# A change to a kernel

A Trainium2 kernel in raw Bass. Each change is traced through the code before it is run; then its result is given, and at the end why.

## The inputs

From the reference program:

~~~python
D_MODEL = 2048
BATCH = 1
SEQ = 512
DEPTH = 2
DEC_BATCH = 8
DEC_SEQ = 4
PAST_LEN = 2048
PAGE_SIZE = 128
N_HEADS = 8
HEAD_DIM = 128
N_KV_HEADS = 2
ATT_W = N_HEADS * HEAD_DIM
KV_W = N_KV_HEADS * HEAD_DIM
N_IDX_HEADS = 16
IDX_DIM = 64
TOPK_MAX = 256
CONV_W = D_MODEL // 2
CONV_K = 31
ROPE_THETA = 500000.0
QBLOCK = 128
EPS = 1e-6
IN_WIDTHS = (ATT_W, KV_W, KV_W, N_IDX_HEADS * IDX_DIM, IDX_DIM, N_IDX_HEADS, ATT_W, 2 * CONV_W, CONV_W, 2 * D_MODEL)
N_IN = sum(IN_WIDTHS)
kernel_name = 'dsa_conformer_gated_hybrid_step'
F32 = jnp.float32
_drawn_inputs = setup_inputs
def setup_inputs(seed: int = 0) -> dict:
    key = jax.random.key(seed)
    ks = jax.random.split(key, 24)
    n_pages = PAST_LEN // PAGE_SIZE
    n_phys = (DEC_BATCH * n_pages * 5) // 4
    nrm = jax.random.normal
    page_table = jax.random.permutation(ks[8], n_phys)[:DEC_BATCH * n_pages].reshape(DEC_BATCH, n_pages).astype(jnp.int32)
    return {
        'x_prompt': nrm(ks[0], (BATCH, SEQ, D_MODEL), F32),
        'x_sample': nrm(ks[1], (DEC_BATCH, DEC_SEQ, D_MODEL), F32),
        'c_prompt': nrm(ks[2], (BATCH, D_MODEL), F32),
        'c_sample': nrm(ks[3], (DEC_BATCH, D_MODEL), F32),
        'cache_k': nrm(ks[4], (DEPTH, n_phys, PAGE_SIZE, N_KV_HEADS, HEAD_DIM), F32),
        'cache_v': nrm(ks[5], (DEPTH, n_phys, PAGE_SIZE, N_KV_HEADS, HEAD_DIM), F32),
        'cache_kidx': nrm(ks[6], (DEPTH, n_phys, PAGE_SIZE, IDX_DIM), F32),
        'state_conv': 0.5 * nrm(ks[7], (DEPTH, DEC_BATCH, CONV_K - 1, CONV_W), F32),
        'page_table': page_table,
        'norm_g': 1.0 + 0.02 * nrm(ks[9], (DEPTH, D_MODEL), F32),
        'w_ada': 0.5 * D_MODEL ** -0.5 * nrm(ks[10], (DEPTH, D_MODEL, 3 * D_MODEL), F32),
        'b_ada': 0.01 * nrm(ks[11], (DEPTH, 3 * D_MODEL), F32),
        'w_in': D_MODEL ** -0.5 * nrm(ks[12], (DEPTH, D_MODEL, N_IN), F32),
        'q_norm_g': 1.0 + 0.02 * nrm(ks[13], (DEPTH, HEAD_DIM), F32),
        'k_norm_g': 1.0 + 0.02 * nrm(ks[14], (DEPTH, HEAD_DIM), F32),
        'idx_k_norm_g': 1.0 + 0.02 * nrm(ks[15], (DEPTH, IDX_DIM), F32),
        'conv_w': CONV_K ** -0.5 * nrm(ks[16], (DEPTH, CONV_K, CONV_W), F32),
        'conv_b': 0.01 * nrm(ks[17], (DEPTH, CONV_W), F32),
        'conv_ln_g': 1.0 + 0.02 * nrm(ks[18], (DEPTH, CONV_W), F32),
        'conv_ln_b': 0.01 * nrm(ks[19], (DEPTH, CONV_W), F32),
        'w_attn_out': ATT_W ** -0.5 * nrm(ks[20], (DEPTH, ATT_W, D_MODEL), F32),
        'w_conv_out': CONV_W ** -0.5 * nrm(ks[21], (DEPTH, CONV_W, D_MODEL), F32),
        'w_out': D_MODEL ** -0.5 * nrm(ks[22], (DEPTH, D_MODEL, D_MODEL), F32),
    }
def setup_inputs(seed=0):
    import zlib
    import numpy as np
    out = dict(_drawn_inputs(seed))
    spreads = {}
    factors = {'cache_k': 4.664,
     'cache_v': 3.641,
     'cache_kidx': 3.973,
     'norm_g': 2.694,
     'b_ada': 3.951,
     'q_norm_g': 8.0,
     'k_norm_g': 2.905,
     'idx_k_norm_g': 2.765,
     'conv_b': 8.0,
     'conv_ln_g': 8.0,
     'conv_ln_b': 8.0}
    for name, (base, spread) in spreads.items():
        noise = np.random.default_rng([zlib.crc32(name.encode()), seed]).standard_normal(out[name].shape)
        drawn = base * np.exp(spread * noise) if base else spread * noise
        out[name] = __import__('jax').numpy.asarray(drawn.astype(out[name].dtype))
    for name, factor in factors.items():
        out[name] = (out[name] * factor).astype(out[name].dtype)
    return out
~~~

## The kernel

This version passes the check below. Parts that the changes do not touch are left out, as marked.

~~~python
from contextlib import ExitStack
import concourse.bass as bass
from concourse import mybir
F32 = mybir.dt.float32
F32R = mybir.dt.float32r
I32 = mybir.dt.int32
ACT = mybir.ActivationFunctionType
ALU = mybir.AluOpType
AX_X = mybir.AxisListType.X
ds = bass.ds
P = 128
DEPTH, DM, SEQ, SEQS, STEPS = 2, 2048, 512, 8, 4
NS = SEQS * STEPS
TOK = SEQ + NS
HALF = TOK // 2
KT = DM // P
PAST, PAGE = 2048, 128
PAGES = PAST // PAGE
NKEY = PAST + STEPS
HEADS, HD, KVH, IH, ID = 8, 128, 2, 16, 64
GROUP = HEADS // KVH
ATT, KVW, CW_, TAPS = HEADS * HD, KVH * HD, DM // 2, 31
HIST = TAPS - 1
TOPK_P = min(256, SEQ // 4)
TOPK_S = min(256, NKEY // 4)
# ... lines 26 to 29 left out
CT_ = CW_ // P
# ... lines 31 to 42 left out
G_GLU, G_MERGE, G_GA, G_GC = 35, 43, 59, 63
N_GROUPS = 83
R_NORM, R_BADA, R_QG, R_KG, R_IG, R_CB, R_LG, R_LB, N_PAR = 0, 16, 64, 65, 66, 67, 75, 83, 91
# ... lines 46 to 90 left out
def trunk_kernel(nc, x_prompt, x_sample, c_prompt, c_sample, cache_k, cache_v, cache_kidx, state_conv, page_table,
# ... lines 92 to 95 left out
    with ExitStack() as ctx:
# ... lines 97 to 100 left out
        gate_spill = nc.dram_tensor("gate_spill", [P, 2 * KT, TOK], F32).ap()
# ... lines 102 to 113 left out
        act_hi = sb("act_hi", [P, KT, TOK], F32R)
        act_lo = sb("act_lo", [P, KT, TOK], F32R)
# ... lines 116 to 119 left out
        x_t = sb("x_t", [P, KT * TOK])
        d_t = sb("d_t", [P, 8, TOK])
        stg = sb("stg", [P, 8 * TOK])
# ... lines 123 to 133 left out
        par = sb("par", [P, N_PAR])
        cw = sb("cw", [P, CT_, TAPS])
        pages = sb("pages", [1, SEQS * PAGES], I32)
        top8 = sb("top8", [P, 8])
# ... lines 138 to 147 left out
        def slot(i):
            return stg[:, i * TOK:(i + 1) * TOK]
        def samp(ap):
            return ap.rearrange("p (b t) -> p b t", t=STEPS)
        x_v = x_t[:, :].rearrange("p (k n) -> p k n", k=KT)
        X8 = 8 * TOK
        def xtile(k):
            return x_t[:, ds(k * TOK, TOK)] if not isinstance(k, int) else x_t[:, k * TOK:(k + 1) * TOK]
        NPR = P * (1 + 2 + 3 + 4)
        qoff = [0, P, 3 * P, 6 * P]
        work_p = x_t[:, 0:NPR]
        work_s = x_t[0:NS, NPR:NPR + NKEY]
        attn_o = x_v[:, 0:8, :]
        bias_p = x_t[:, X8:X8 + NPR]
        bias_s = x_t[0:NS, X8 + NPR:X8 + NPR + NKEY]
        state_rows = x_t[0:120, NPR + NKEY:NPR + NKEY + 512].rearrange("p (s h n) -> p s h n", s=2, h=2)
        tail2 = X8 + NPR + NKEY
        qi_all = x_t[:, tail2:tail2 + SEQS * 64].rearrange("p (b n) -> p b n", b=SEQS)
        u_tok = x_t[0:NS, tail2:tail2 + 512].rearrange("p (s h n) -> p s h n", s=2, h=2)
        p_tail = x_t[0:NS, tail2 + 512:tail2 + 512 + NS]
        conv_rows = stg[0:TAPS, 6 * TOK:6 * TOK + CW_]
# ... lines 169 to 175 stand in the diff
        probs_p = stg[:, 0:4096].rearrange("p (s h n) -> p s h n", s=2, h=4)
        pt_p = k_turned[:, 0, 0:1024].rearrange("p (s n) -> p s n", s=2)
        probs_s = stg[0:NS, 0:NKEY]
        bias_rep = stg[0:NS, NKEY:2 * NKEY]
        raw_odd = d_t[:, :, :].rearrange("p k n -> p (k n)")[:, 0:4096].rearrange("p (i k n) -> p i k n", i=4, k=4)
        def ada_raw(i, odd):
            return raw_odd[:, i] if odd else raw[:, i]
        def ada_hi(i):
            return act_hi[:, 4 * i:4 * i + 4, 0:256]
        def ada_lo(i):
            return act_lo[:, 4 * i:4 * i + 4, 0:256]
        def accv(m):
            return acc[:, 2 * m:2 * m + 2, 0:HALF]
        names = """passed w_landed0 w_landed1 w_landed2 w_landed3 odd_landed0 odd_landed1 odd_landed2 odd_landed3 w_hi w_lo w_used acc0_ready acc0_free acc1_free
            params_in params_turned params_done state_copied row_ready mod_turned mod_done
            sq_ready xsum ssq_x rstd_x h_ready h_hi h_lo
            aux_ready swap_used std_ready rope_done tok_turned tok_done tok_stored q_spilled
            dots_ready relu_done score_done kx_landed0 kx_landed1 kx_turned_ps kx_copied sdots_ready srelu_done mixed score_s_done diag_done
# ... lines 194 to 198 left out
            ga_in0 ga_in1 ga_in2 ga_in3 ag_ready split_hi split_lo gates_in0 gates_in1 gates_used merged_hi merged_lo x_old_in0 x_old_in1 x_new_done
# ... lines 200 to 203 left out
        S = type("Sems", (), sems)
# ... lines 205 to 208 left out
        act_stored, gates_in, x_old_in = [S.act_stored0, S.act_stored1], [S.gates_in0, S.gates_in1], [S.x_old_in0, S.x_old_in1]
# ... lines 210 to 226 left out
        class Steps:
            def __init__(self, e, s):
                self.e, self.s, self.n = e, s, 0
            def then(self, ins):
                ins.then_inc(self.s, 1)
                self.n += 1
            def wait(self, back=0):
                self.e.wait_ge(self.s, self.n - back)
            def close(self):
                self.wait()
                self.e.sem_clear(self.s)
                self.n = 0
# ... lines 239 to 249 left out
        def _(sp):
# ... lines 251 to 256 left out
            sp.wait_ge(pro_copied, 2 * KT)
# ... lines 258 to 260 left out
            def load(i, g, pieces):
                hold(sp, S.w_lo, 4 * g + i + 1)
                for dst, src, inc in pieces:
                    sp.dma_start(dst, src.rearrange("a (t p) n -> p (a t) n", p=P)).then_inc(w_landed[i], inc)
            with sp.Fori(0, DEPTH) as l:
                sp.sem_inc(S.w_lo, 4)
                one = ds(l, 1)
                def load_pages(dst, cache, b, landed):
                    for g0 in range(0, PAGES, 8):
                        numbers = [sp.value_load(pages[0:1, ds(b * PAGES + (g0 + g), 1)], min_val=0, max_val=n_phys - 1) for g in range(8)]
                        for g, page in enumerate(numbers):
                            sp.dma_start(dst[:, g0 + g, :], cache[one, ds(page, 1)]).then_inc(landed, 16)
                def load_ada(g, odd, first=False):
                    for i in range(4):
                        if not first:
                            hold(sp, S.w_lo, 4 * g + (i - 3))
                        place, landed, inc = (ada_raw(i, odd), odd_landed[i], 48) if odd else (ada_raw(i, odd), w_landed[i], 96)
# ... lines 278 to 280 left out
                for r0, n, src in ((R_NORM, 16, norm_g), (R_BADA, 48, b_ada), (R_QG, 1, q_norm_g), (R_KG, 1, k_norm_g),
                                   (R_CB, 8, conv_b), (R_LG, 8, conv_ln_g), (R_LB, 8, conv_ln_b)):
                    sp.dma_start(par_rows[r0:r0 + n, :], src[one, :].rearrange("a (r p) -> (a r) p", p=P)).then_inc(S.params_in, 16)
# ... lines 284 to 286 left out
                sp.dma_start(cv_sample[one, :, 0:HIST - STEPS, :].rearrange("a b k c -> (a b) k c"),
                             state_conv[one, :, STEPS:HIST, :].rearrange("a b k c -> (a b) k c")).then_inc(S.state_copied, 16)
                load_ada(1, True, first=True)
# ... lines 290 to 292 left out
                def load_in(g0, n, col):
                    with sp.Fori(0, n) as c:
                        for i in range(4):
                            load(i, g0 + c, [(raw[:, i], w_in[one, 512 * i:512 * i + 512, ds(c * 256 + col, 256)], 48)])
# ... lines 297 to 302 left out
                def load_glu(c):
                    for i in range(4):
                        rows = slice(512 * i, 512 * i + 512)
                        load(i, G_GLU + c, [(raw[:, i, :, 0:128], w_in[one, rows, ds(c * P + C_GLU, P)], 16),
                                            (raw[:, i, :, 128:256], w_in[one, rows, ds(c * P + (C_GLU + CW_), P)], 32)])
                load_glu(0)
                sp.wait_ge(S.rope_done, 2 + 21)
                sp.dma_start(q_spill, x_v[:, 0:8, :]).then_inc(S.q_spilled, 16)
                sp.wait_ge(S.tok_done, 1)
                for dst, dsts, src in ((k_prompt, k_sample, k_tok), (v_prompt, v_sample, v_tok)):
                    sp.dma_start(dst[one].rearrange("a b (t p) h d -> p (a b t) (h d)", p=P), src[:, 0:4, :]).then_inc(S.tok_stored, 16)
# ... lines 314 to 320 stand in the diff
                    load_pages(kx_pages[:, b % 2], cache_kidx, b, kx_landed[b % 2])
                def load_state(c, s):
                    hold(sp, S.state_used, c + 1)
                    sp.dma_start(state_rows[:, s], state_conv[one].rearrange("a b k c -> (a b k) c")[:, ds(c * P, P)].rearrange(
                        "(h r) c -> r h c", h=2)).then_inc(state_in[s], 16)
                sp.wait_ge(S.q_spilled, 16)
# ... lines 327 to 331 left out
                load_glu(7)
                load_state(7, 1)
                load_in(G_MERGE, 16, C_MG)
                load_in(G_GA, 4, C_GA)
# ... lines 336 to 342 stand in the diff
                sp.dma_start(q_att[:, :, :], q_spill).then_inc(S.q_back, 16)
                sp.wait_ge(S.bias_done, 1)
                sp.dma_start(bias_spill, bias_s).then_inc(S.bias_stored, 16)
                rows_k = cache_k.rearrange("l g p h d -> l g p (h d)")
# ... lines 347 to 351 left out
                def load_rest(b):
                    hold(sp, S.sraw_done, b + 1)
                    for r in range(HEADS):
                        sp.dma_start(bias_rep[STEPS * r:STEPS * r + STEPS, :], bias_spill[ds(b * STEPS, STEPS), :]).then_inc(S.brep_in, 16)
# ... lines 356 to 360 left out
                with sp.Fori(0, SEQS - 1) as b:
                    load_k(b + 1)
                    load_rest(b)
                load_rest(SEQS - 1)
# ... lines 365 to 367 left out
                        sp.wait_ge(S.ag_ready, h - 3)
                    sp.dma_start(slot(h % 4), ga_spill[:, h, :]).then_inc(ga_in[h % 4], 16)
                def load_gates(c, s):
                    sp.wait_ge(S.split_lo, 16)
# ... lines 372 to 378 stand in the diff
                        load_branches(cc * 2 + (s + 1))
                load_gates(6, 0)
                load_branches(7)
                load_gates(7, 1)
                hold(sp, x_kept, l * 16 + 16)
                with sp.Fori(0, 4) as cc:
                    for s in range(2):
                        c = cc * 2 + s
                        for i in range(4):
                            load(i, G_OUT + c, [(raw[:, i], w_out[one, 512 * i:512 * i + 512, ds(c * 256, 256)], 48)])
                        sp.wait_ge(S.gates_used, 2 + 8)
                        hold(sp, S.x_new_done, c * 2 + 2)
                        sp.dma_start(stg[:, 2 * s * TOK:(2 * s + 2) * TOK].rearrange("p (k n) -> p k n", k=2),
                                     x_spill[:, ds(c * 2, 2), :]).then_inc(x_old_in[s], 16)
                sp.wait_ge(S.x_new_done, 4 + KT)
# ... lines 394 to 397 left out
            for t, (t0, n) in enumerate(TT):
                sp.wait_ge(y_copied, 4 * (t + 1))
                dst = y_prompt[0, t0:t0 + n, :] if t < 4 else y_sample.rearrange("b t n -> (b t) n")
                sp.dma_start(dst, x_rows[0:n, t, :]).then_inc(y_stored, 16)
# ... lines 402 to 404 left out
        def _(pool):
            end_of_layer(pool, 1)
            def lo(i, g):
                hold(pool, S.w_hi, 4 * g + i + 1)
                pool.tensor_tensor(w_lo_t[:, i % 2], raw[:, i], w_hi_t[:, i % 2].bitcast(F32), ALU.subtract).then_inc(S.w_lo, 1)
# ... lines 410 to 415 left out
            with pool.Fori(0, DEPTH) as l:
                pool.sem_inc(S.h_lo, 2)
                with pool.Fori(0, KT // 2) as kk:
                    for s in range(2):
                        kt = kk * 2 + s
                        hold(pool, S.h_hi, kt + 1)
                        pool.tensor_tensor(act_lo[:, ds(kt, 1), :].rearrange("p a n -> p (a n)"), slot(4 + s),
# ... lines 423 to 436 stand in the diff
                end_of_layer(pool, l + 2)
        @block.scalar
        def _(act):
            act.wait_ge(eps_set, 1)
            for k in range(KT):
                act.wait_ge(pro_turned, k + 1)
                act.activation(x_v[:, k, 0:SEQ], acc[:, 2 * (k % 2), :], ACT.Copy).then_inc(pro_copied, 1)
                act.activation(x_v[:, k, SEQ:TOK], acc[:, 2 * (k % 2) + 1, 0:NS], ACT.Copy).then_inc(pro_copied, 1)
            act.wait_ge(pro_turned, KT + 1)
# ... lines 446 to 453 left out
            def split_ada(i, g, cc, odd, first=False):
                hold(act, odd_landed[i] if odd else w_landed[i], cc * 48 + 48 if odd else cc * 96 + 96)
                if not first:
                    hold(act, S.w_used, 4 * g + (i - 1))
                act.activation(ada_hi(i), ada_raw(i, odd), ACT.Copy).then_inc(S.w_hi, 1)
            with act.Fori(0, DEPTH) as l:
                for i in range(4):
                    split_ada(i, 0, 0, False, first=True)
# ... lines 462 to 465 left out
                def modulation(cc, with_x):
                    for s in range(2):
# ... lines 468 to 471 left out
                        if with_x:
                            hold(act, S.xsum, g + 1)
                            act.activation(slot(s), xtile(g), ACT.Square).then_inc(S.sq_ready, 1)
# ... lines 475 to 488 left out
                with act.Fori(0, KT // 2) as kk:
                    for s in range(2):
                        kt = kk * 2 + s
                        hold(act, S.h_ready, kt + 1)
                        act.activation(act_hi[:, ds(kt, 1), :].rearrange("p a n -> p (a n)"), slot(4 + s), ACT.Copy).then_inc(S.h_hi, 1)
# ... lines 494 to 528 left out
                for u in range(4 * 8):
                    n = P * (u // 8 + 1)
                    act.wait_ge(S.dots_ready, u + 1)
                    if u >= 2:
                        act.wait_ge(S.score_done, u - 1)
# ... lines 534 to 542 left out
                with act.Fori(0, 4) as cc:
                    for s in range(2):
# ... lines 545 to 554 left out
                        act.activation(pair(slot(2 + s)), accv(1), ACT.Sigmoid).then_inc(acc_free[1], 1)
# ... lines 556 to 559 left out
                        act.dma_start(cv_prompt[ds(l, 1), :, :, ds(c * P, P)].rearrange("a b k c -> (a b k) c"),
                                      u_tok[0:HIST, s, 0, :]).then_inc(u_stored[s], 16)
                        act.dma_start(cv_sample[ds(l, 1), :, HIST - STEPS:HIST, ds(c * P, P)].rearrange("a b k c -> (a b) k c"),
                                      u_tok[:, s, 1, :]).then_inc(u_stored[s], 16)
                act.wait_ge(S.u_done, 2 + 8)
                def gates(g0, n, n0, func, dst, tile0):
                    with act.Fori(0, n) as c:
                        g = g0 + c
                        hi(2, g)
                        hi(3, g)
                        hi(0, g + 1)
                        for m in range(2):
                            if m == 1:
                                hi(1, g + 1)
                            ready(m, g, g - G_IN)
                            hold(act, act_stored[m], c * 16 + (n0 // 2 + 1) * 16)
# ... lines 576 to 582 stand in the diff
                    act.wait_ge(S.cent_done, j + 1)
# ... lines 584 to 597 stand in the diff
                with act.Fori(0, 4) as c:
                    g = G_GC + c
                    hi(2, g)
                    hi(3, g)
# ... lines 602 to 634 left out
                for n in range(16):
                    if n < 8:
                        act.wait_ge(S.pv_s, 1 + 8)
                        act.activation(act_hi[:, n, :], d_t[:, n, :], ACT.Copy).then_inc(S.split_hi, 1)
                    else:
                        act.wait_ge(S.ag_ready, n - 7)
                        act.activation(act_lo[:, n - 8, :], slot(4 + n % 4), ACT.Copy).then_inc(S.split_hi, 1)
# ... lines 642 to 648 left out
                for k in range(KT):
                    act.wait_ge(S.gates_used, 2 + 8)
                    act.activation(act_hi[:, k, :], xtile(k), ACT.Copy).then_inc(S.merged_hi, 1)
# ... lines 652 to 663 left out
        def _(pe):
# ... lines 665 to 677 left out
            def group(g, sets, rhs=None, before=None):
                for b0, b1, a0, a1 in sets:
                    for i in range(b0, b1 + 1):
                        hold(pe, S.w_lo, 4 * g + i + 5)
                        if before:
                            pe.wait_ge(before[0], before[1] + 4 * (i + 1))
                        for m in range(2):
                            if i == b0:
                                hold(pe, acc_free[m], (a0, a1)[m] + 1)
                            for k in range(4):
                                kt = 4 * (i - b0) + k
# ... lines 689 to 703 left out
            with pe.Fori(0, DEPTH) as l:
# ... lines 705 to 739 left out
                pe.wait_ge(S.xsum, 2 + KT)
# ... lines 741 to 816 left out
                def mix_x(f):
                    b, ch = divmod(f, 4)
                    pe.wait_ge(S.srelu_done, f + 1)
                    pe.matmul(acc[0:NS, ch, :], wi_mix[:, b, :], relu_s[:, f % 2, :], start=b == 0,
                              stop=b == SEQS - 1).then_inc(S.mixed, 1)
# ... lines 822 to 830 left out
                for b in range(SEQS):
                    last = pe.matmul(aux[0:64, 2, STEPS * b:STEPS * b + STEPS], qi_all[0:64, b, :],
                                     ki_new[0:64, SEQ + STEPS * b:SEQ + STEPS * b + STEPS], start=True, stop=True)
                last.then_inc(S.sdots_ready, 1)
                pe.wait_ge(S.srelu_done, NF + 1)
                for b in range(SEQS):
                    last = pe.matmul(aux[0:NS, 1, 0:STEPS], wi_mix[:, b, :], relu_tail[:, STEPS * b:STEPS * b + STEPS],
                                     start=b == 0, stop=b == SEQS - 1)
                last.then_inc(S.mixed, 1)
                pe.wait_ge(S.score_s_done, 1)
                with pe.Fori(0, 4) as cc:
                    for s in range(2):
# ... lines 843 to 851 left out
                        pe.transpose(aux[0:HIST, 1, 0:P], u_pad[s][:, SEQ:SEQ + HIST], ident)
                        last = pe.transpose(aux[0:NS, 1, P:2 * P], slot(s)[:, SEQ:TOK], ident)
                        last.then_inc(S.u_turned, 1)
                def plain(g0, n):
                    with pe.Fori(0, n) as c:
                        group(g0 + c, [(0, 3, g0 + c - G_IN, g0 + c - G_IN)], of_h)
# ... lines 858 to 867 stand in the diff
                pe.wait_ge(S.acc1_free, 1 + 43)
                def logits(u):
                    qt, g = divmod(u, KVH)
                    n = P * (qt + 1)
# ... lines 872 to 911 left out
                def sample_logits(b):
# ... lines 913 to 916 left out
                    for ch in range(5):
                        for g in range(KVH):
                            n = 512 if ch < 4 else STEPS
# ... lines 920 to 922 left out
                def sample_values(b):
                    hold(pe, S.ps_ready, b + 1)
                    for k in range(PAGES):
# ... lines 926 to 929 left out
                    for g in range(KVH):
                        for k in range(PAGES + 1):
                            v = v_pages[:, k, g * HD:(g + 1) * HD] if k < PAGES else v_tok[0:NS, 4, g * HD:(g + 1) * HD]
                            p = p_turned[:, k, 16 * g:16 * g + 16] if k < PAGES else p_turned[0:NS, k, 16 * g:16 * g + 16]
                            last = pe.matmul(aux[:, 3, 16 * g:16 * g + 16], v, p, start=k == 0, stop=k == PAGES)
                    last.then_inc(S.pv_s, 1)
                turn_k(0)
                with pe.Fori(0, SEQS - 1) as b:
                    sample_logits(b)
                    turn_k(b + 1)
                    hold(pe, S.k_cp_a, b * 4 + 9)
                    hold(pe, S.k_cp_b, b * 4 + 9)
                    sample_values(b)
# ... lines 943 to 952 stand in the diff
            for t, (t0, n) in enumerate(TT):
                for f in range(4):
                    i = 4 * t + f
                    if i >= 4:
# ... lines 957 to 961 left out
        def _(dve):
            dve.memset(eps[:, :], EPS).then_inc(eps_set, 1)
            dve.wait_ge(pro_c, 2)
            dve.tensor_tensor(c_split[:, :, 9:18], slot(0)[:, 0:144].rearrange("p (k n) -> p k n", n=9),
                              c_split[:, :, 0:9].bitcast(F32), ALU.subtract).then_inc(pro_c, 1)
# ... lines 967 to 969 left out
            def bc(ap, n):
                return ap.unsqueeze(2).to_broadcast([ap.shape[0], ap.shape[1], n])
            with dve.Fori(0, DEPTH) as l:
# ... lines 973 to 979 left out
                dve.tensor_copy(cw[:, :, :].rearrange("p j k -> p (j k)"), aux[:, 3, 0:CT_ * TAPS]).then_inc(S.params_done, 1)
                def rest_ada(g, odd):
                    for i in range(4):
                        hold(dve, S.w_hi, 4 * g + (i + 1))
                        dve.tensor_tensor(ada_lo(i), ada_raw(i, odd), ada_hi(i).bitcast(F32), ALU.subtract).then_inc(S.w_lo, 1)
                def mod_columns(g, s):
                    hold(dve, S.mod_turned, g + 3)
                    dve.tensor_tensor(mod[:, ds(g * 2, 2), :], aux[:, 2 + s, 0:18].rearrange("p (a n) -> p a n", n=9),
                                      bc(par[:, ds(g * 2 + R_BADA, 2)], 9), ALU.add).then_inc(S.mod_done, 1)
                def modulation(cc, with_x):
                    for s in range(2):
                        g = cc * 2 + s
                        rest_ada(g + 2, s == 1)
                        if with_x:
                            hold(dve, S.sq_ready, g + 1)
                            hold(dve, S.xsum, g + 2)
                            dve.tensor_tensor(slot(2), slot(2), slot(s), ALU.add).then_inc(S.xsum, 1)
# ... lines 997 to 1008 left out
                for i in range(2):
                    dve.wait_ge(S.w_hi, 4 * G_IN + i + 1)
                    dve.tensor_tensor(w_lo_t[:, i], raw[:, i], w_hi_t[:, i].bitcast(F32), ALU.subtract).then_inc(S.w_lo, 1)
# ... lines 1012 to 1018 left out
                with dve.Fori(0, KT // 2) as kk:
                    for s in range(2):
                        st.then(dve.tensor_tensor(slot(s), xtile(kk * 2 + s), slot(3), ALU.mult))
                    for s in range(2):
                        kt = kk * 2 + s
                        gain, shift = mod[:, ds(kt + 16, 1), :].rearrange("p a n -> p (a n)"), mod[:, ds(kt, 1), :].rearrange("p a n -> p (a n)")
                        hold(dve, S.h_lo, kt + 1)
                        st.wait(back=1)
                        st.then(dve.tensor_tensor(samp(slot(4 + s)[:, SEQ:TOK]), samp(slot(s)[:, SEQ:TOK]), bc(gain[:, 1:9], STEPS), ALU.mult))
                        st.then(dve.tensor_scalar(slot(4 + s)[:, 0:SEQ], slot(s)[:, 0:SEQ], gain[:, 0:1], shift[:, 0:1], ALU.mult, ALU.add))
                        st.wait()
                        dve.tensor_tensor(samp(slot(4 + s)[:, SEQ:TOK]), samp(slot(4 + s)[:, SEQ:TOK]), bc(shift[:, 1:9], STEPS),
                                          ALU.add).then_inc(S.h_ready, 1)
                    st.close()
                def rope(m, aux_n, jn, cos, sin, out, rows=P):
                    hold(dve, S.aux_ready, aux_n + 1)
                    e = pair(slot(6 + m))
                    dve.tensor_tensor(e, aux[:, 2:4, 0:HALF], tabv(sin), ALU.mult).then_inc(S.swap_used, 1)
                    st.then(dve.tensor_tensor(slot(m), slot(m), tab[:, cos:cos + TOK], ALU.mult))
                    st.wait()
                    if jn is None:
                        dve.tensor_tensor(out, slot(6 + m), slot(m), ALU.add).then_inc(S.rope_done, 1)
# ... lines 1041 to 1046 left out
                    dve.tensor_tensor(out, slot(6 + m), slot(4 + m), ALU.mult).then_inc(S.rope_done, 1)
# ... lines 1048 to 1069 left out
                dve.tensor_tensor(wi_mix[:, :, :], mixin, tab[0:64, T_MASK:T_MASK + SEQS * NS].rearrange("p (b n) -> p b n", b=SEQS),
                                  ALU.mult).then_inc(S.tok_done, 1)
                for half in range(2):
                    for h in range(2):
                        src = d_t[64 * h:64 * h + 64, :, SEQ:TOK].rearrange("p j (b t) -> p b j t", t=STEPS)
                        dst = qi_all[64 * half:64 * half + 64, :, 32 * h:32 * h + 32].rearrange("p b (j t) -> p b j t", t=STEPS)
                        last = dve.tensor_copy(dst, src)
                last.then_inc(S.diag_done, 1)
                for u in range(4 * 8):
# ... lines 1079 to 1089 left out
                    dve.scalar_tensor_tensor(out=score, in0=relu_p[:, u % 2, 1, 0:n], scalar=w[1], in1=score,
                                             op0=ALU.mult, op1=ALU.add).then_inc(S.score_done, 1)
                    dve.wait_ge(S.score_done, u + 1)
# ... lines 1093 to 1095 left out
                st.close()
                for f in range(4 * SEQS):
# ... lines 1098 to 1102 left out
                dve.wait_ge(S.sdots_ready, 4 * SEQS + 1)
                dve.tensor_scalar(relu_tail, aux[0:64, 2, 0:NS], 0.0, None, ALU.max).then_inc(S.srelu_done, 1)
                dve.wait_ge(S.mixed, 4 * SEQS + 1)
                st.then(dve.tensor_copy(bias_s[:, 0:PAST].rearrange("p (c n) -> p c n", c=4), acc[0:NS, :, :]))
                dve.tensor_tensor(bias_s[:, PAST:NKEY], aux[0:NS, 1, 0:STEPS], tab[0:NS, T_UMS:T_UMS + STEPS], ALU.min).then_inc(S.score_s_done, 1)
                dve.wait_ge(S.score_s_done, 1)
                st.close()
# ... lines 1110 to 1113 left out
                for s in range(2):
                    st.then(dve.memset(u_pad[s][:, 0:HIST], 0.0))
                st.close()
                with dve.Fori(0, 4) as cc:
                    for s in range(2):
                        c = cc * 2 + s
                        u = u_pad[s]
                        us = u[:, SEQ + HIST:UB].rearrange("p (b k) -> p b k", b=SEQS)
                        hold(dve, S.state_used, c + 3)
                        dve.tensor_copy(us[:, :, 0:HIST], aux[:, 0, 0:240].rearrange("p (b k) -> p b k", b=SEQS)).then_inc(S.state_turned, 1)
                        hold(dve, S.state_turned, c + 2)
                        a0 = G_GLU - G_IN
                        hold(dve, S.acc0_free, c + (a0 + 2))
                        hold(dve, S.acc1_free, c + (a0 + 2))
                        st.then(dve.tensor_tensor(u[:, HIST:HIST + SEQ], slot(s)[:, 0:SEQ], slot(2 + s)[:, 0:SEQ], ALU.mult))
                        st.then(dve.tensor_tensor(slot(s)[:, SEQ:TOK], slot(s)[:, SEQ:TOK], slot(2 + s)[:, SEQ:TOK], ALU.mult))
                        st.wait()
                        dve.tensor_copy(us[:, :, HIST:HIST + STEPS], samp(slot(s)[:, SEQ:TOK])).then_inc(S.u_done, 1)
                        hold(dve, S.u_done, c + 3)
                        st.close()
                        d = d_t[:, ds(c, 1), :].rearrange("p a n -> p (a n)")
                        dp, dd = d[:, 0:SEQ], samp(d[:, SEQ:TOK])
                        w = cw[:, ds(c, 1), :].rearrange("p a k -> p (a k)")
                        b = par[:, ds(c + R_CB, 1)]
                        st.then(dve.tensor_scalar(dp, u[:, 0:SEQ], w[:, 0:1], b, ALU.mult, ALU.add))
                        st.then(dve.tensor_scalar(dd, us[:, :, 0:STEPS], w[:, 0:1], b, ALU.mult, ALU.add))
                        for k in range(1, TAPS):
                            for out, src in ((dp, u[:, k:k + SEQ]), (dd, us[:, :, k:k + STEPS])):
                                st.wait(back=1)
                                st.then(dve.scalar_tensor_tensor(out=out, in0=src, scalar=w[:, k:k + 1], in1=out, op0=ALU.mult, op1=ALU.add))
                        st.close()
                st.then(dve.tensor_tensor(slot(7), d_t[:, 0, :], d_t[:, 1, :], ALU.add))
                for j in range(2, CT_):
                    st.wait()
                    ins = dve.tensor_tensor(slot(7), slot(7), d_t[:, j, :], ALU.add)
                    st.then(ins) if j < CT_ - 1 else ins.then_inc(S.mean_in, 1)
                st.close()
                def best(work, scores, m8, rounds, first=False):
                    if first:
                        st.then(dve.max(m8, scores))
                        st.wait()
                        st.then(dve.match_replace(work, m8, scores, NEG))
                        st.close()
                    with dve.Fori(0, rounds) as _r:
                        st.then(dve.max(m8, work))
                        st.wait()
                        st.then(dve.match_replace(work, m8, work, NEG))
                        st.close()
                def as_bias(work, scores):
                    st.then(dve.tensor_tensor(scores, work, scores, ALU.is_equal))
                    st.wait()
                    st.then(dve.tensor_scalar(scores, scores, -BIG, None, ALU.mult))
                dve.wait_ge(S.q_spilled, 16)
                for qt in range(1, QT):
                    sl = slice(qoff[qt], qoff[qt] + P * (qt + 1))
                    best(work_p[:, sl], bias_p[:, sl], top8[:, :], TOPK_P // 8 - 1, first=True)
                    as_bias(work_p[:, sl], bias_p[:, sl])
                st.close()
                dve.wait_ge(S.mean_done, 1)
                for j in range(CT_):
                    dve.tensor_tensor(d_t[:, j, :], d_t[:, j, :], slot(2), ALU.subtract).then_inc(S.cent_done, 1)
                for j in range(CT_):
                    dve.wait_ge(S.csq_done, j + 1)
                    if j == 0:
                        dve.tensor_copy(slot(6), slot(4)).then_inc(S.cvar_in, 1)
# ... lines 1179 to 1191 stand in the diff
                st.wait()
                dve.sem_inc(S.bias_done, 1)
                st.close()
                dve.wait_ge(S.silu_done, CT_)
                with dve.Fori(0, 4) as c:
                    for m in range(2):
                        d = d_t[:, ds(c * 2 + m, 1), :].rearrange("p a n -> p (a n)")
                        hold(dve, acc_free[m], c + (G_GC - G_IN + 2))
                        dve.tensor_tensor(d, d, slot(m), ALU.mult).then_inc(S.gc_done, 1)
                dve.wait_ge(S.gc_done, 2 + 8)
                for u in range(8):
# ... lines 1203 to 1209 left out
                    for h in range(GROUP):
                        ins = dve.tensor_tensor_reduce(out=probs_p[:, u % 2, h, 0:n], in0=acc[:, h, 0:n], in1=bias, scale=HD ** -0.5,
                                                       scalar=NEG, op0=ALU.add, op1=ALU.max, accum_out=stat[:, h:h + 1])
                    ins.then_inc(S.probs_raw, 1)
                    dve.wait_ge(S.probs_raw, u + 1)
                    dve.tensor_scalar(stat[:, 4:8], stat[:, 0:4], -1.0, None, ALU.mult).then_inc(S.ppeak_done, 1)
# ... lines 1216 to 1233 left out
                def k_copies(b):
# ... lines 1235 to 1237 left out
                    dve.tensor_copy(k_turned[:, :, PAST:NKEY], k_new[:, :, ds(b * STEPS + SEQ, STEPS)]).then_inc(S.q_one_done, 1)
# ... lines 1239 to 1242 left out
                def soft1(b):
                    hold(dve, S.logits_s, b + 1)
                    hold(dve, S.brep_in, b * 128 + 128)
                    st.then(dve.tensor_tensor_reduce(out=probs_s[:, 0:PAST], in0=acc[0:NS, :, :].rearrange("p c n -> p (c n)"),
                                                     in1=bias_rep[:, 0:PAST], scale=HD ** -0.5, scalar=NEG, op0=ALU.add, op1=ALU.max,
                                                     accum_out=stat[0:NS, 0:1]))
                    st.then(dve.tensor_tensor_reduce(out=probs_s[:, PAST:NKEY], in0=aux[0:NS, 0, 0:STEPS], in1=bias_rep[:, PAST:NKEY],
                                                     scale=HD ** -0.5, scalar=NEG, op0=ALU.add, op1=ALU.max, accum_out=stat[0:NS, 3:4]))
                    st.close()
                    dve.tensor_scalar(stat[0:NS, 1:2], stat[0:NS, 0:1], stat[0:NS, 3:4], -1.0, ALU.max, ALU.mult).then_inc(S.sraw_done, 1)
                def soft2(b):
# ... lines 1254 to 1256 left out
                    st.wait()
                    st.then(dve.tensor_scalar(probs_s, probs_s, stat[0:NS, 12:13], None, ALU.mult))
                    st.close()
                    dve.tensor_copy(p_tail[:, ds(b * STEPS, STEPS)], probs_s[:, PAST:NKEY]).then_inc(S.ps_ready, 1)
                    hold(dve, S.pts_ps, b + 1)
                    st.then(dve.tensor_copy(p_turned[:, 0:PAGES, :].rearrange("p k n -> p (k n)"), aux[:, 1, :]))
                    dve.tensor_copy(p_turned[0:NS, PAGES, :], aux[0:NS, 2, 0:NS]).then_inc(S.pts_done, 1)
                    st.close()
                    hold(dve, S.pv_s, b + 2)
                    dve.tensor_copy(attn_o[:, 0:HEADS, ds(b * STEPS + SEQ, STEPS)],
                                    aux[:, 3, 0:32].rearrange("p (h t) -> p h t", t=STEPS)).then_inc(S.ao_s, 1)
                k_copies(0)
                with dve.Fori(0, SEQS - 1) as b:
                    soft1(b)
                    k_copies(b + 1)
# ... lines 1272 to 1277 stand in the diff
                        dve.wait_ge(S.split_lo, 8 + h - 3)
                    dve.wait_ge(S.ao_s, 8)
                    dve.tensor_tensor(slot(4 + h % 4), attn_o[:, h, :], slot(h % 4), ALU.mult).then_inc(S.ag_ready, 1)
                dve.sem_inc(S.gates_used, 2)
                with dve.Fori(0, 4) as cc:
                    for s in range(2):
                        c = cc * 2 + s
                        g = G_MG + c
                        hold(dve, gates_in[s], cc * 32 + 32)
                        hold(dve, S.acc0_ready, c * 2 + (43 + 1))
                        dve.tensor_tensor(pair(xtile(c * 2)), accv(0), pair(slot(4 * s)), ALU.mult).then_inc(acc_free[0], 1)
                        hold(dve, S.w_used, 4 * g + (2 + 2))
                        dve.tensor_tensor(pair(xtile(c * 2 + 1)), accv(1), pair(slot(4 * s + 1)), ALU.mult).then_inc(acc_free[1], 1)
                        hold(dve, S.acc0_ready, c * 2 + (43 + 2))
                        dve.tensor_tensor(pair(slot(4 * s + 2)), accv(0), pair(slot(4 * s + 2)), ALU.mult).then_inc(acc_free[0], 1)
                        hold(dve, acc_free[0], c * 2 + (43 + 2 + 1))
                        st.then(dve.tensor_tensor(xtile(c * 2), xtile(c * 2), slot(4 * s + 2), ALU.add))
                        hold(dve, S.w_used, 4 * g + (4 + 2))
                        dve.tensor_tensor(pair(slot(4 * s + 3)), accv(1), pair(slot(4 * s + 3)), ALU.mult).then_inc(acc_free[1], 1)
                        hold(dve, acc_free[1], c * 2 + (43 + 2 + 1))
# ... lines 1298 to 1304 stand in the diff
                        g = G_OUT + c
                        hold(dve, x_old_in[s], cc * 16 + 16)
                        for m in range(2):
                            if m == 0:
# ... lines 1309 to 1312 left out
                            gate = mod[:, ds(k + 32, 1), :].rearrange("p a n -> p (a n)")
                            old = slot(2 * s + m)
                            st.then(dve.scalar_tensor_tensor(out=pair(xtile(k)), in0=accv(m), scalar=gate[:, 0:1], in1=pair(old),
                                                             op0=ALU.mult, op1=ALU.add))
                            dve.tensor_tensor(samp(slot(4 + 2 * s + m)[:, 0:NS]), samp(acc[:, 2 * m + 1, HALF - NS:HALF]), bc(gate[:, 1:9], STEPS),
                                              ALU.mult).then_inc(acc_free[m], 1)
                            hold(dve, acc_free[m], c + (59 + 2))
                            st.close()
                            xs = x_t[:, ds(k * TOK + SEQ, NS)]
                            dve.tensor_tensor(xs, slot(4 + 2 * s + m)[:, 0:NS], old[:, SEQ:TOK], ALU.add).then_inc(S.x_new_done, 1)
                end_of_layer(dve, l + 2)
_INS = ['x_prompt', 'x_sample', 'c_prompt', 'c_sample', 'cache_k', 'cache_v', 'cache_kidx', 'state_conv', 'page_table',
        'norm_g', 'w_ada', 'b_ada', 'w_in', 'q_norm_g', 'k_norm_g', 'idx_k_norm_g', 'conv_w', 'conv_b', 'conv_ln_g',
        'conv_ln_b', 'w_attn_out', 'w_conv_out', 'w_out']
_OUTS = [(1, SEQ, DM), (SEQS, STEPS, DM), (DEPTH, 1, SEQ, KVH, HD), (DEPTH, 1, SEQ, KVH, HD), (DEPTH, 1, SEQ, ID),
         (DEPTH, 1, HIST, CW_), (DEPTH, SEQS, STEPS, KVH, HD), (DEPTH, SEQS, STEPS, KVH, HD), (DEPTH, SEQS, STEPS, ID),
# ... lines 1329 to 1348 left out
~~~

## The check

Each version is built for the chip and then run in the instruction-level simulator with its race detector on. The run must end, and the outputs must be finite and agree with the reference within bounds. A version can fail by a data race, a semaphore race, a deadlock, NaN or inf, wrong values, a read of memory that it has not written, or a refusal by the build. The simulator fills memory that was never written with NaN and refuses most reads of bytes that still belong to an earlier tile.

## Change 1, to the kernel above

~~~diff
--- before.py
+++ after.py
@@ -169,7 +169,7 @@
         UB = SEQ + HIST + SEQS * (HIST + STEPS)
         u_pad = [stg[:, 4 * TOK + s * UB:4 * TOK + (s + 1) * UB] for s in range(2)]
         relu_p = stg[:, 0:2048].rearrange("p (s h n) -> p s h n", s=2, h=2)
-        kx_pages = stg[:, 0:2048].rearrange("p (s g n) -> p s g n", s=2, g=PAGES)
+        kx_pages = d_t[:, :, :].rearrange("p k n -> p (k n)")[:, 0:2048].rearrange("p (s g n) -> p s g n", s=2, g=PAGES)
         kx_turned = stg[:, 2048:2560].rearrange("p (s n) -> p s n", s=2)
         relu_s = stg[0:64, 3072:4096].rearrange("p (s n) -> p s n", s=2)
         relu_tail = stg[0:64, 4096:4096 + NS]
@@ -314,7 +314,6 @@
                     sp.dma_start(dsts[one].rearrange("a b t h d -> (a b t) (h d)"), src[0:NS, 4, :]).then_inc(S.tok_stored, 16)
                 sp.dma_start(ki_prompt[one].rearrange("a b (t p) d -> p (a b t) d", p=P), ki_tok[:, 0:4, :]).then_inc(S.tok_stored, 16)
                 sp.dma_start(ki_sample[one].rearrange("a b t d -> (a b t) d"), ki_tok[0:NS, 4, :]).then_inc(S.tok_stored, 16)
-                sp.wait_ge(S.score_done, 32)
                 for b in range(SEQS):
                     if b >= 2:
                         sp.wait_ge(S.kx_turned_ps, 4 * (b - 1))
@@ -336,7 +335,7 @@
                 load_in(G_GC, 4, C_GC)
                 def load_branches(c):
                     for i in range(4):
-                        w = w_attn_out if i < 2 else w_conv_out
+                        w = w_conv_out if i < 2 else w_attn_out
                         load(i, G_MG + c, [(raw[:, i], w[one, 512 * (i % 2):512 * (i % 2) + 512, ds(c * 256, 256)], 48)])
                 load_branches(0)
                 sp.wait_ge(S.w_used, 4 * G_MG + 2)
@@ -372,7 +371,7 @@
                     hold(sp, S.gates_used, c + 1)
                     for a in range(2):
                         sp.dma_start(stg[:, (4 * s + 2 * a) * TOK:(4 * s + 2 * a + 2) * TOK].rearrange("p (k n) -> p k n", k=2),
-                                     gate_spill[:, ds(c * 2 + a * KT, 2), :]).then_inc(gates_in[s], 16)
+                                     gate_spill[:, ds(c * 2 + (1 - a) * KT, 2), :]).then_inc(gates_in[s], 16)
                 with sp.Fori(0, 3) as cc:
                     for s in range(2):
                         load_gates(cc * 2 + s, s)
@@ -423,14 +422,11 @@
                                            act_hi[:, ds(kt, 1), :].rearrange("p a n -> p (a n)").bitcast(F32), ALU.subtract).then_inc(S.h_lo, 1)
                 pool.wait_ge(S.w_lo, 4 + 4 * G_IN + 2)
                 groups(G_IN, 43)
-                for n in range(16):
-                    pool.wait_ge(S.split_hi, n + 1)
-                    dst, src = (act_hi, d_t[:, n, :]) if n < 8 else (act_lo, slot(4 + n % 4))
-                    pool.tensor_tensor(dst[:, 8 + n % 8, :], src, dst[:, n % 8, :].bitcast(F32), ALU.subtract).then_inc(S.split_lo, 1)
+                pool.wait_ge(S.split_lo, 8)
+                for n in range(8):
+                    pool.wait_ge(S.split_hi, 8 + n + 1)
+                    pool.tensor_tensor(act_lo[:, 8 + n, :], slot(4 + n % 4), act_lo[:, n, :].bitcast(F32), ALU.subtract).then_inc(S.split_lo, 1)
                 groups(G_MG, 8)
-                for k in range(KT):
-                    pool.wait_ge(S.merged_hi, k + 1)
-                    pool.tensor_tensor(act_lo[:, k, :], xtile(k), act_hi[:, k, :].bitcast(F32), ALU.subtract).then_inc(S.merged_lo, 1)
                 groups(G_OUT, 7)
                 lo(2, N_GROUPS - 1)
                 lo(3, N_GROUPS - 1)
@@ -576,7 +572,7 @@
                             act.activation(pair(slot(m)), accv(m), func).then_inc(acc_free[m], 1)
                             hold(act, acc_free[m], g - G_IN + 2)
                             act.dma_start(dst[:, ds(c * 2 + (tile0 + m), 1), :].rearrange("p a n -> p (a n)"), slot(m)).then_inc(act_stored[m], 16)
-                gates(G_MERGE, 4, 0, ACT.Sigmoid, gate_spill, 0)
+                gates(G_MERGE, 7, 0, ACT.Sigmoid, gate_spill, 0)
                 act.wait_ge(S.mean_ps, 1)
                 act.activation(pair(slot(2)), aux[:, 0:2, 0:HALF], ACT.Copy, scale=1.0 / CW_).then_inc(S.mean_done, 1)
                 for j in range(CT_):
@@ -584,14 +580,14 @@
                     if j >= 2:
                         act.wait_ge(S.cvar_in, j - 1)
                     act.activation(slot(4 + j % 2), d_t[:, j, :], ACT.Square).then_inc(S.csq_done, 1)
-                gates(G_MERGE + 4, 4, 8, ACT.Sigmoid, gate_spill, 8)
+                gates(G_MERGE + 7, 4, 14, ACT.Sigmoid, gate_spill, 14)
                 act.wait_ge(S.var_ps, 1)
                 act.activation(pair(slot(3)), aux[:, 2:4, 0:HALF], ACT.Sqrt, scale=1.0 / CW_, bias=eps[:, :]).then_inc(S.cstd_done, 1)
                 for j in range(CT_):
                     act.wait_ge(S.ln_done, j + 1)
                     act.activation(d_t[:, j, :], d_t[:, j, :], ACT.Silu, scale=par[:, R_LG + j:R_LG + j + 1],
                                    bias=par[:, R_LB + j:R_LB + j + 1]).then_inc(S.silu_done, 1)
-                gates(G_MERGE + 8, 8, 16, ACT.Sigmoid, gate_spill, 16)
+                gates(G_MERGE + 11, 5, 22, ACT.Sigmoid, gate_spill, 22)
                 gates(G_GA, 4, 32, ACT.Silu, ga_spill, 0)
                 for m in range(2):
                     act.wait_ge(act_stored[m], 16 + 20 * 16)
@@ -858,10 +854,10 @@
                 plain(G_MERGE, 4)
                 pe.wait_ge(S.mean_in, 1)
                 fp32_pair(0, ones, slot(7)).then_inc(S.mean_ps, 1)
-                plain(G_MERGE + 4, 4)
+                plain(G_MERGE + 4, 7)
                 pe.wait_ge(S.cvar_in, CT_)
                 fp32_pair(2, ones, slot(6)).then_inc(S.var_ps, 1)
-                plain(G_MERGE + 8, 16)
+                plain(G_MERGE + 11, 13)
                 pe.wait_ge(S.q_back, 16)
                 pe.wait_ge(S.bias_done, 1)
                 pe.wait_ge(S.acc0_free, 1 + 43)
@@ -943,10 +939,12 @@
                     hold(pe, S.pts_done, b + 1)
                 sample_logits(SEQS - 1)
                 sample_values(SEQS - 1)
-                pe.wait_ge(S.split_lo, 16)
-                with pe.Fori(0, 8) as c:
+                def branches(c, before=None):
                     group(G_MG + c, [(0, 1, c * 2 + 43, c * 2 + 43), (2, 3, c * 2 + 44, c * 2 + 44)],
-                          lambda i, kt: (act_lo[:, kt, :], act_lo[:, 8 + kt, :]) if i < 2 else (act_hi[:, kt, :], act_hi[:, 8 + kt, :]))
+                          lambda i, kt: (act_hi[:, kt, :], act_hi[:, 8 + kt, :]) if i < 2 else (act_lo[:, kt, :], act_lo[:, 8 + kt, :]), before)
+                branches(0, (S.split_lo, 0))
+                with pe.Fori(1, 8) as c:
+                    branches(c)
                 with pe.Fori(0, 8) as c:
                     group(G_OUT + c, [(0, 3, c + 59, c + 59)], of_h, before=(S.merged_lo, 0))
                 end_of_layer(pe, l + 2)
@@ -1179,13 +1177,13 @@
                     else:
                         dve.wait_ge(S.cvar_in, j)
                         dve.tensor_tensor(slot(6), slot(6), slot(4 + j % 2), ALU.add).then_inc(S.cvar_in, 1)
-                best(work_s, bias_s, top8[0:NS, :], 15, first=True)
+                best(work_s, bias_s, top8[0:NS, :], 9, first=True)
                 dve.wait_ge(S.cstd_done, 1)
                 st.then(dve.reciprocal(slot(3), slot(3)))
                 st.close()
                 for j in range(CT_):
                     dve.tensor_tensor(d_t[:, j, :], d_t[:, j, :], slot(3), ALU.mult).then_inc(S.ln_done, 1)
-                best(work_s, bias_s, top8[0:NS, :], TOPK_S // 8 - 16)
+                best(work_s, bias_s, top8[0:NS, :], TOPK_S // 8 - 10)
                 as_bias(work_s, bias_s)
                 st.close()
                 st.then(dve.tensor_copy(bias_p[:, 0:P], tab[:, T_TRIB:T_TRIB + P]))
@@ -1272,6 +1270,9 @@
                     soft2(b)
                 soft1(SEQS - 1)
                 soft2(SEQS - 1)
+                for n in range(8):
+                    dve.wait_ge(S.split_hi, n + 1)
+                    dve.tensor_tensor(act_hi[:, 8 + n, :], d_t[:, n, :], act_hi[:, n, :].bitcast(F32), ALU.subtract).then_inc(S.split_lo, 1)
                 for h in range(HEADS):
                     dve.wait_ge(ga_in[h % 4], 16 * (h // 4 + 1))
                     if h >= 4:
@@ -1298,7 +1299,9 @@
                         st.close()
                         dve.tensor_tensor(xtile(c * 2 + 1), xtile(c * 2 + 1), slot(4 * s + 3), ALU.add).then_inc(S.gates_used, 1)
                 dve.sem_inc(S.x_new_done, 4)
-                dve.wait_ge(S.merged_lo, 16)
+                for k in range(KT):
+                    dve.wait_ge(S.merged_hi, k + 1)
+                    dve.tensor_tensor(act_lo[:, k, :], xtile(k), act_hi[:, k, :].bitcast(F32), ALU.subtract).then_inc(S.merged_lo, 1)
                 with dve.Fori(0, 4) as cc:
                     for s in range(2):
                         c = cc * 2 + s
~~~

### Trace

1. The hunks in order.
 - `kx_pages`: moves from `stg[:, 0:2048]` to the first 2048 floats per partition of `d_t`.
 - SP: `wait_ge(S.score_done, 32)` before the index page loads is removed.
 - `load_branches`: the weights swap, so i<2 is conv and i>=2 is attention.
 - `load_gates`: the halves of `gate_spill` swap by `(1 - a) * KT`.
 - Pool: keeps only splits 8..15 on `act_lo`, behind `split_lo` 8, and loses the merged splits.
 - ACT gates: the chunks become 7, 4, 5 with offsets 0, 14, 22.
 - PE plain: 4, 7, 13.
 - PE branches: hi and lo operands swap, and iteration 0 is peeled with `before=(S.split_lo, 0)`.
 - DVE: top-k rounds are 9 and `TOPK_S // 8 - 10`. DVE takes splits 0..7 into `act_hi` and the 16 merged splits.

2. Extent of the new `kx_pages`. TOK = 544, so `d_t` holds 8*544 = 4352 floats per partition. The view takes 2048 = 2*16*64, which fits. Half 0 (b even) is floats 0..1023: all of tile 0 and floats 0..479 of tile 1. Half 1 is floats 1024..2047: the rest of tile 1, tile 2, and the first 416 floats of tile 3. Size closes.

3. What does `d_t` hold when SP starts these loads? The DVE code right after the `wi_mix` product reads it: `src = d_t[64 * h:64 * h + 64, :, SEQ:TOK]`, copied into `qi_all` as `last = dve.tensor_copy(dst, src)`, four copies, with `last.then_inc(S.diag_done, 1)`. The sample columns of the rotated index queries are therefore live in `d_t` columns 512..543 of every tile. Tile 0's columns 512..543 are floats 512..543, inside half 0. Tile 1's are 1056..1087 and tile 2's are 1600..1631, inside half 1.

4. Does anything order the first load after those reads? SP's printed sequence is `sp.wait_ge(S.rope_done, 2 + 21)`, the `q_spill` store, `sp.wait_ge(S.tok_done, 1)`, the token stores, then `for b in range(SEQS)`. For b = 0 and b = 1 the guard `if b >= 2` is not taken. `load_pages` adds only `value_load`s of `pages` before `sp.dma_start(dst[:, g0 + g, :], ...)`. No store completion is waited for there either. The wait that used to cover this, `score_done` 32, is gone.

5. Could `tok_done` cover the reads? The DVE line that increments it is `dve.tensor_tensor(wi_mix..., ALU.mult).then_inc(S.tok_done, 1)`, and the four `d_t` copies come after it in the DVE program. Reaching `tok_done` 1 says nothing about later DVE instructions. `diag_done` is raised by the last copy, and no SP line from the `rope_done` wait to the page loads waits on it. `rope_done` 23 signals that queries were written to `d_t`, not that they were read.

6. Trip by hand. DVE raises `tok_done` to 1. SP passes, issues its stores, then issues page 0 of b = 0 into `d_t` floats 0..63, and page 8 into floats 512..575. DVE copies from floats 512..543 with no edge to that DMA. The Trainium skill's DMA page says that the ordering an author has is a completion semaphore, and that any wait happens on the issuing sequencer before dispatch; here the sequencer has none against the copies. This is an unordered read and write of the same SBUF bytes.

7. The prompt scores make it worse. The u loop, `for u in range(4 * 8)`, follows the copies. Its PE dot products come in left-out lines, so their operand is not printed. The only query tile set seen in this phase is `d_t`, and columns 0..511 would be what those dots read, up to `score_done` 32. The race in step 6 does not depend on it.

8. For b >= 2, `sp.wait_ge(S.kx_turned_ps, 4 * (b - 1))` orders reuse of each half after its transposes. This part closes; b = 0 and 1 are the unguarded trips.

9. Gate chunks. ACT's hold is `c * 16 + (n0 // 2 + 1) * 16`. At n0 = 14, c = 0 it is 128 = 16 + 7*16. At n0 = 22 it is 192 = 16 + 11*16. Groups 7 + 4 + 5 = 16 and last tile 22 + 9 = 31 match. Closes.

10. Could PE and ACT deadlock at the new boundaries? PE does 4 groups, `mean_ps`, then 7 groups. ACT drains groups 0..6, then waits `mean_ps`, already raised after group 3. PE may stall inside group 7 for `w_lo`, while ACT's squares need only `cent_done` and `cvar_in` from DVE. ACT then drains 7..10, PE waits `cvar_in` 8 and raises `var_ps`. PE total is 4 + 7 + 13 = 24, as before. No cycle.

11. Top-k: TOPK_S = min(256, 513) = 256, so 32 rounds of eight. New: 1 + 9 + 22 = 32. Old: 1 + 15 + 16 = 32. Closes.

12. Splits. DVE raises `split_lo` to 8, and Pool waits for 8 before adding to it, so counts stay ordered. PE iteration 0 waits 4, 8, 12, 16 for i = 0..3. i = 0 uses `act_hi` 0..3 and 8..11, ready at 4. i = 2 uses `act_lo` 0..3 and 8..11, ready at 12. DVE's h = 4 waits `split_lo` 9, which needs Pool n = 0, fed by `ag_ready` 1. Closes.

13. Swap consistency. The first set is now conv weights with `act_hi`, which holds the `d_t` split. `slot(4 * s)` now holds tiles from `KT`, the second gate half. The second set pairs attention weights with `act_lo` and the first half. The sum is symmetric. The merged splits on DVE follow `merged_hi` k+1, and PE waits `merged_lo` 4*(i+1). ACT's merged hi does not depend on DVE's later work. Closes.

14. Weighing. The other hunks count out. The page load into `d_t` for b = 0 has no ordering against DVE's `qi_all` copies, on any schedule, and likely none against the prompt dot products. A race detector should meet this in layer 0, before corrupted scores reach an output comparison. The forecast is a data race on `d_t`.

Verdict before the run: it fails with a data race (chance of passing: 4 in 100).

### Result

The version failed with a data race.

~~~text
RaceCondition: Single-core race (core 0)
WRITE(d_t) without proper synchronization with prior op READ(d_t) which is PE instruction #3126, but this WRITE is only synchronized with PE instructions through #3125. The current op is SDMA packets on HWDGE queue of SP (qSPDynamicHW) engines 0,1,2,3,4,5,6,7,8,9,10,11,12,13,14,15 (#181 on engine 0).
Prior Instruction I-8227 :  PE Matmult wait:S[tok_done]>=1 out=[dt.float32@aux_set:[[2048, 128], [1, 128]]] in=[dt.float32@ki_new_set:[[544, 64], [1, 128]], dt.float32@d_t_set:[[4352, 64], [1, 128]]] start_tensor_calc=True stop_tensor_calc=True tile_size=(64, 128) tile_position=(0, 0) 
Current Instruction I-487 :  SP DMACopy out=[dt.float32@d_t_set:[[4352, 128], [1, 64]], R64[SP_bcreg0_lo:SP_bcreg0_hi]] in=[dt.float32@in_cache_kidx_dram_set:R[SP_tmp_485][[64, 128], [1, 64]], R64[SP_bcreg0_lo:SP_bcreg0_hi]] queue=qSPDynamicHW mode=Copy oob_is_err=True cce_op=AluOpType.bypass single_packet=False ant_dge_precooked=True  update:S[kx_landed0]+=16
~~~

## Trying a fix

Steps 4 to 7 found this fault. Step 7's dot products supply the reported pair: PE #3126 (I-8227) reads `d_t`, and SP's page DMA I-487, raising `kx_landed0`, is ordered only through #3125. Step 6's DVE copies need an edge too. Waiting on `dots_ready` 32 and `score_done` 1 before the loads covers both.

~~~diff
--- before.py
+++ after.py
@@ -315,4 +315,6 @@
                 sp.dma_start(ki_prompt[one].rearrange("a b (t p) d -> p (a b t) d", p=P), ki_tok[:, 0:4, :]).then_inc(S.tok_stored, 16)
                 sp.dma_start(ki_sample[one].rearrange("a b t d -> (a b t) d"), ki_tok[0:NS, 4, :]).then_inc(S.tok_stored, 16)
+                sp.wait_ge(S.dots_ready, 32)
+                sp.wait_ge(S.score_done, 1)
                 for b in range(SEQS):
                     if b >= 2:
~~~

ACT consumes `dots_ready` at u + 1 up to 32, so 32 should mark the last prompt product. The first `score_done` follows the four `qi_all` copies in DVE order, and its later increments follow the first. Neither count needs an index page, so no cycle appears. The remaining risks are a read of `d_t` in left-out lines and a fault in the moved splits or gate chunks that the early race hid; the printed counts there close. Chance of passing: 84 in 100.

The patched version passed the check.

The run confirms that the two waits close every race the check sees; the patched version was not run on a chip. The patch cures the fault and gives up the overlap of the page loads with the prompt dot products. That `dots_ready` 32 marks the last of them rests partly on left-out PE lines. The removed `score_done` 32 in the same place would cover both readers too, with a later start. The two waits were not tested apart.

## Why change 1 failed

The deciding rule rests on the Trainium skill's DMA page, where any semaphore wait happens on the issuing sequencer before dispatch: against another engine's reads, a DMA is held back by a wait on its issuing engine that covers those reads. The semaphore count that starts the readers of a buffer cannot by itself order a load after them.

In the original kernel `kx_pages` lay in `stg[:, 0:2048]`, sharing bytes with `relu_p` and not with `d_t`, and the old wait put the loads after the scores. In the failing version a chip could compute scores from cache bytes (not run).

The trace in hindsight. Steps 3 to 5 decided it: `d_t` still live, no wait after `tok_done`. The trace led with DVE's `qi_all` copies; the message names the PE dot that step 7 put second, on left-out lines, as "would be what those dots read", and so confirms the `d_t` operand. The DVE pair stays unreported but follows from the printed code. Step 8 rests on left-out PE lines for when `kx_turned_ps` rises. The patched version keeps the gate chunks, top-k rounds and split moves of steps 9 to 13, and passed with them.

To carry over. When a buffer is moved onto another tensor or the wait before its first fill is removed, list every reader of the new bytes on each engine and check that the fill waits on something raised after those reads, not on the semaphore count that starts them.
